# Reordering of the context-token transposes, their evacuations and the norm-factor broadcast in the opening phase, with the PSUM evacuations shared out between two engines

A Trainium2 kernel in Tile, reviewed for correctness before it was run.

## The reference

~~~python
import jax, jax.numpy as jnp
from jax import lax
import numpy as np
D_MODEL = 1024
BATCH = 1
SEQ = 512
DEPTH = 1
CTX_LEN = 256
GRID_W = 64
N_SUB = 3
N_MOD = 3 * N_SUB
FFN_HIDDEN = 2816
GLA_HEADS = 4
GLA_DK = 128
GLA_DV = 256
GLA_KEY = GLA_HEADS * GLA_DK
GLA_VAL = GLA_HEADS * GLA_DV
GLA_RANK = 16
GLA_TAU = 16.0
GLA_CHUNK = 64
LRU_WIDTH = 1024
LRU_BLOCKS = 8
LRU_BW = LRU_WIDTH // LRU_BLOCKS
LRU_C = 8.0
CONV_K = 4
EPS = 1e-6
IN_SIZES = (GLA_KEY, GLA_KEY, GLA_VAL, GLA_VAL, GLA_RANK, GLA_RANK,
            LRU_WIDTH, LRU_WIDTH, D_MODEL, D_MODEL)
IN_WIDTH = 2 * GLA_KEY + 2 * GLA_VAL + 2 * GLA_RANK + 2 * LRU_WIDTH + 2 * D_MODEL
kernel_name = "hybrid_gla_rglru_macaron_prefix_block"
def rmsnorm(x, w):
    xf = x.astype(jnp.float32)
    y = xf * lax.rsqrt(jnp.mean(xf * xf, axis=-1, keepdims=True) + EPS)
    return (y * w.astype(jnp.float32)).astype(x.dtype)
def modulate(h, w, shift, scale):
    return rmsnorm(h, w) * (1.0 + scale) + shift
def swiglu(u, wi, wo):
    gate, up = jnp.split(u @ wi, 2, axis=-1)
    return (jax.nn.silu(gate) * up) @ wo
def ffn_half(t, m, s, nw, wi, wo):
    u = modulate(t, nw, m[3 * s], m[3 * s + 1])
    return t + 0.5 * m[3 * s + 2] * swiglu(u, wi, wo)
def flip(t):
    return jnp.flip(t, axis=1)
def dwconv_centred(t, w, b):
    L = t.shape[1]
    left = CONV_K // 2
    tp = jnp.pad(t, ((0, 0), (left, CONV_K - 1 - left), (0, 0)))
    out = b
    for j in range(CONV_K):
        out = out + tp[:, j:j + L] * w[j]
    return out
def gla_chunk(q, k, v, log_a, s0, strict):
    Bn, T, H, DK = q.shape
    DV = v.shape[-1]
    n = T // GLA_CHUNK
    q = q.reshape(Bn, n, GLA_CHUNK, H, DK)
    k = k.reshape(Bn, n, GLA_CHUNK, H, DK)
    v = v.reshape(Bn, n, GLA_CHUNK, H, DV)
    b = jnp.cumsum(log_a.reshape(Bn, n, GLA_CHUNK, H, DK), axis=2)
    b_last = b[:, :, -1:]
    q_dec = q * jnp.exp(b)
    k_inv = k * jnp.exp(-b)
    k_end = k * jnp.exp(b_last - b)
    scores = jnp.einsum('bnihd,bnjhd->bnhij', q_dec, k_inv)
    mask = jnp.tril(jnp.ones((GLA_CHUNK, GLA_CHUNK), dtype=bool), -1 if strict else 0)
    scores = jnp.where(mask, scores, 0.0)
    o_intra = jnp.einsum('bnhij,bnjhe->bnihe', scores, v)
    def step(s, inp):
        qd, ke, vv, bl = inp
        o = jnp.einsum('bihd,bhde->bihe', qd, s)
        s = s * jnp.exp(bl)[..., None] + jnp.einsum('bjhd,bjhe->bhde', ke, vv)
        return s, o
    xs = (jnp.moveaxis(q_dec, 1, 0), jnp.moveaxis(k_end, 1, 0),
          jnp.moveaxis(v, 1, 0), jnp.moveaxis(b_last[:, :, 0], 1, 0))
    s_fin, o_inter = lax.scan(step, s0, xs)
    o = o_intra + jnp.moveaxis(o_inter, 0, 1)
    return o.reshape(Bn, T, H, DV), s_fin
def rglru_scan(xc, w_r, b_r, w_i, b_i, lam, h0):
    Bn, T, W = xc.shape
    xb = xc.reshape(Bn, T, LRU_BLOCKS, LRU_BW)
    r = jax.nn.sigmoid(jnp.einsum('btnc,ncd->btnd', xb, w_r).reshape(Bn, T, W) + b_r)
    i = jax.nn.sigmoid(jnp.einsum('btnc,ncd->btnd', xb, w_i).reshape(Bn, T, W) + b_i)
    log_a = -LRU_C * r * jax.nn.softplus(-lam)
    a = jnp.exp(log_a)
    u = jnp.sqrt(-jnp.expm1(2.0 * log_a)) * (i * xc)
    def combine(e1, e2):
        a1, b1 = e1
        a2, b2 = e2
        return a1 * a2, a2 * b1 + b2
    a_cum, h_zero = lax.associative_scan(combine, (a, u), axis=1)
    h = a_cum * h0[:, None] + h_zero
    return h, h[:, -1]
def token_mixer(proj, conv_fn, init, lp, need_out):
    (fup, fb, gnorm_w, conv_w, conv_b, lru_wr, lru_br, lru_wi, lru_bi, lru_lam,
     w_out_gla, w_out_lru, w_o) = lp
    dt = proj.dtype
    split_idx = [int(s) for s in np.cumsum(IN_SIZES)[:-1]]
    q, k, v, g, fd_f, fd_b, xl, yl, ga, gb = jnp.split(proj, split_idx, axis=-1)
    Bn, T, _ = proj.shape
    f32 = jnp.float32
    def heads(t, d):
        return t.astype(f32).reshape(Bn, T, GLA_HEADS, d)
    qh = heads(q, GLA_DK) * (GLA_DK ** -0.5)
    kh = heads(k, GLA_DK)
    vh = heads(v, GLA_DV)
    la_f = heads(jax.nn.log_sigmoid(fd_f @ fup[0] + fb[0]), GLA_DK) / GLA_TAU
    la_b = heads(jax.nn.log_sigmoid(fd_b @ fup[1] + fb[1]), GLA_DK) / GLA_TAU
    s_f0, s_b0, h_f0, h_b0 = init
    o_f, s_f = gla_chunk(qh, kh, vh, la_f, s_f0, False)
    o_b, s_b = gla_chunk(flip(qh), flip(kh), flip(vh), flip(la_b), s_b0, True)
    xc = conv_fn(xl, conv_w, conv_b).astype(f32)
    hf, h_f = rglru_scan(xc, lru_wr[0], lru_br[0], lru_wi[0], lru_bi[0], lru_lam[0], h_f0)
    hb, h_b = rglru_scan(flip(xc), lru_wr[1], lru_br[1], lru_wi[1], lru_bi[1], lru_lam[1], h_b0)
    states = (s_f, s_b, h_f, h_b)
    if not need_out:
        return None, states
    o = o_f + flip(o_b)
    o = rmsnorm(o, gnorm_w) * jax.nn.silu(heads(g, GLA_DV))
    y_gla = o.reshape(Bn, T, GLA_VAL).astype(dt) @ w_out_gla
    y_lru = ((hf + flip(hb)).astype(dt) * jax.nn.gelu(yl)) @ w_out_lru
    merged = jax.nn.sigmoid(ga) * y_gla + jax.nn.sigmoid(gb) * y_lru
    return merged @ w_o, states
def setup_inputs(seed: int = 0) -> dict:
    key = jax.random.key(seed)
    ks = jax.random.split(key, 32)
    nrm = jax.random.normal
    D = D_MODEL
    p = (jax.random.uniform(ks[25], (DEPTH, 2, LRU_WIDTH), minval=0.9, maxval=0.999)) ** (1.0 / LRU_C)
    return {
        "x": nrm(ks[0], (BATCH, SEQ, D)),
        "c": nrm(ks[1], (BATCH, D)),
        "ctx": nrm(ks[2], (BATCH, CTX_LEN, D)),
        "c_ctx": nrm(ks[3], (D,)),
        "w_ada": nrm(ks[4], (DEPTH, D, N_MOD * D)) * (0.5 * D ** -0.5),
        "b_ada": nrm(ks[5], (DEPTH, N_MOD * D)) * 0.02,
        "norm_w": 1.0 + 0.05 * nrm(ks[6], (DEPTH, N_SUB, D)),
        "ffn1_wi": nrm(ks[7], (DEPTH, D, 2 * FFN_HIDDEN)) * D ** -0.5,
        "ffn1_wo": nrm(ks[8], (DEPTH, FFN_HIDDEN, D)) * FFN_HIDDEN ** -0.5,
        "ffn2_wi": nrm(ks[9], (DEPTH, D, 2 * FFN_HIDDEN)) * D ** -0.5,
        "ffn2_wo": nrm(ks[10], (DEPTH, FFN_HIDDEN, D)) * FFN_HIDDEN ** -0.5,
        "w_in": nrm(ks[11], (DEPTH, D, IN_WIDTH)) * D ** -0.5,
        "gla_fup": nrm(ks[12], (DEPTH, 2, GLA_RANK, GLA_KEY)) * GLA_RANK ** -0.5,
        "gla_fb": nrm(ks[13], (DEPTH, 2, GLA_KEY)) * 0.1,
        "gla_norm_w": 1.0 + 0.05 * nrm(ks[14], (DEPTH, GLA_DV)),
        "conv_w": nrm(ks[15], (DEPTH, CONV_K, LRU_WIDTH)) * CONV_K ** -0.5,
        "conv_b": nrm(ks[16], (DEPTH, LRU_WIDTH)) * 0.02,
        "lru_wr": nrm(ks[17], (DEPTH, 2, LRU_BLOCKS, LRU_BW, LRU_BW)) * LRU_BW ** -0.5,
        "lru_br": nrm(ks[18], (DEPTH, 2, LRU_WIDTH)) * 0.02,
        "lru_wi": nrm(ks[19], (DEPTH, 2, LRU_BLOCKS, LRU_BW, LRU_BW)) * LRU_BW ** -0.5,
        "lru_bi": nrm(ks[20], (DEPTH, 2, LRU_WIDTH)) * 0.02,
        "lru_lam": jnp.log(p) - jnp.log1p(-p),
        "w_out_gla": nrm(ks[21], (DEPTH, GLA_VAL, D)) * GLA_VAL ** -0.5,
        "w_out_lru": nrm(ks[22], (DEPTH, LRU_WIDTH, D)) * LRU_WIDTH ** -0.5,
        "w_o": nrm(ks[23], (DEPTH, D, D)) * D ** -0.5,
        "final_norm_w": 1.0 + 0.05 * nrm(ks[24], (D,)),
    }
def reference(x, c, ctx, c_ctx, w_ada, b_ada, norm_w, ffn1_wi, ffn1_wo, ffn2_wi, ffn2_wo,
              w_in, gla_fup, gla_fb, gla_norm_w, conv_w, conv_b, lru_wr, lru_br, lru_wi,
              lru_bi, lru_lam, w_out_gla, w_out_lru, w_o, final_norm_w):
    Bn, T, _ = x.shape
    rows = T // GRID_W
    def lat_conv(t, w, b):
        return dwconv_centred(t.reshape(Bn * rows, GRID_W, t.shape[-1]), w, b).reshape(Bn, T, t.shape[-1])
    f32 = jnp.float32
    zero_init = (jnp.zeros((Bn, GLA_HEADS, GLA_DK, GLA_DV), f32),
                 jnp.zeros((Bn, GLA_HEADS, GLA_DK, GLA_DV), f32),
                 jnp.zeros((Bn, LRU_WIDTH), f32),
                 jnp.zeros((Bn, LRU_WIDTH), f32))
    h, hc = x, ctx
    for l in range(DEPTH):
        last = l == DEPTH - 1
        mod = (jax.nn.silu(c) @ w_ada[l] + b_ada[l]).reshape(Bn, N_MOD, 1, D_MODEL)
        mod_c = (jax.nn.silu(c_ctx) @ w_ada[l] + b_ada[l]).reshape(N_MOD, D_MODEL)
        lat_m = [mod[:, j] for j in range(N_MOD)]
        ctx_m = [mod_c[j] for j in range(N_MOD)]
        lp = (gla_fup[l], gla_fb[l], gla_norm_w[l], conv_w[l], conv_b[l], lru_wr[l], lru_br[l],
              lru_wi[l], lru_bi[l], lru_lam[l], w_out_gla[l], w_out_lru[l], w_o[l])
        h = ffn_half(h, lat_m, 0, norm_w[l, 0], ffn1_wi[l], ffn1_wo[l])
        hc = ffn_half(hc, ctx_m, 0, norm_w[l, 0], ffn1_wi[l], ffn1_wo[l])
        uc = modulate(hc, norm_w[l, 1], ctx_m[3], ctx_m[4]) @ w_in[l]
        yc, ctx_states = token_mixer(uc, dwconv_centred, zero_init, lp, not last)
        u = modulate(h, norm_w[l, 1], lat_m[3], lat_m[4]) @ w_in[l]
        y, _ = token_mixer(u, lat_conv, ctx_states, lp, True)
        h = h + lat_m[5] * y
        h = ffn_half(h, lat_m, 2, norm_w[l, 2], ffn2_wi[l], ffn2_wo[l])
        if not last:
            hc = hc + ctx_m[5] * yc
            hc = ffn_half(hc, ctx_m, 2, norm_w[l, 2], ffn2_wi[l], ffn2_wo[l])
    return rmsnorm(h, final_norm_w)
_drawn_inputs = setup_inputs
def setup_inputs(seed=0):
    import zlib
    import numpy as np
    out = dict(_drawn_inputs(seed))
    spreads = {}
    factors = {'gla_fup': 3.137,
     'gla_fb': 8.0,
     'gla_norm_w': 8.0,
     'lru_br': 64.0,
     'lru_bi': 37.34,
     'conv_b': 3.064}
    for name, (base, spread) in spreads.items():
        noise = np.random.default_rng([zlib.crc32(name.encode()), seed]).standard_normal(out[name].shape)
        drawn = base * np.exp(spread * noise) if base else spread * noise
        out[name] = __import__('jax').numpy.asarray(drawn.astype(out[name].dtype))
    for name, factor in factors.items():
        out[name] = (out[name] * factor).astype(out[name].dtype)
    return out
~~~

## The kernel before

This version deadlocked:

~~~text
DeadlockException: Deadlock detected!
Tile sm_69_416 (needed by I-417, InstMatmult from kernel.py::676) is waiting for a slot of tag 'sm' of pool 'ps_1' (bufs=8); all of that tag's slots are held by sm_36_284, sm_37_285, sm_44_313, sm_45_314, sm_62_388, sm_63_393, sm_65_402, sm_66_407.
Tile raw_111_781 (needed by I-782, InstDMACopy from kernel.py::92) is waiting for a slot of tag 'raw' of pool 'ring1' (bufs=3); all of that tag's slots are held by raw_110_779, raw_51_338, raw_71_445.
If the tiles on a line above must be live at the same time, raise bufs= for their tag or give some of them another tag.
  line 1752, in kernel: with _tile.TileContext(nc) as tc:
~~~

Parts that the change does not touch are left out, as marked.

~~~python
from contextlib import ExitStack, contextmanager
from itertools import chain, cycle
import concourse.bass as bass
import concourse.tile as tile
from concourse import mybir
from concourse.masks import make_identity
from concourse._compat import with_exitstack
F32 = mybir.dt.float32
F32R = mybir.dt.float32r
I32 = mybir.dt.int32
AF = mybir.ActivationFunctionType
ALU = mybir.AluOpType
AX = mybir.AxisListType
PSUM = bass.MemoryType.PSUM
ORDERED = (mybir.EngineType.PE, mybir.EngineType.Activation, mybir.EngineType.DVE)
P = 128
D = 1024
KT = D // P
SEQ = 512
CTX = 256
TOK = SEQ + CTX
HID = 2816
HM = HID // P
HEADS = 4
DK = 128
DV = 256
CH = 64
TAU = 16.0
EPS = 1e-6
O_Q, O_K, O_V, O_G, O_FD, O_XL, O_YL, O_GA, O_GB = 0, 512, 1024, 2048, 3072, 3104, 4128, 5152, 6176
class Block:
    def __init__(self, ctx, tc, a):
        self.tc, self.nc, self.a = tc, tc.nc, a
        pool = lambda name, bufs=1, **k: ctx.enter_context(tc.tile_pool(name=name, bufs=bufs, **k))
# ... lines 35 to 44 left out
    def psum(self, pairs):
        self.banks.close()
        self.pairs = pairs
        pool = lambda n: self.banks.enter_context(self.tc.tile_pool(name=self.n("ps"), bufs=n, space=PSUM, reuse_waits="tile"))
# ... lines 49 to 51 left out
    def big(self):
        return self.ps.tile([P, 1024], F32, tag="mm", name=self.n("mm"))
    def small(self):
        return self.pss.tile([P, 512], F32, tag="sm", name=self.n("sm"))
# ... lines 56 to 70 left out
    def in_order(self):
# ... lines 72 to 75 left out
        for i in traced[n:]:
            e = i.engine
            if e in ORDERED:
                if e in last:
                    self.tc.add_manual_dep(i, last[e], mybir.DependencyInfo(mybir.DependencyClass.NoSync, mybir.DependencyReason.DATA),
                                           reason="in_order")
                last[e] = i.name
    def load_raw(self, parts, kts):
        out = []
        for k in range(0, kts, 4):
            n = min(4, kts - k)
            pool, bufs = next(self.raw_pools)
            raw = pool.tile([P, 4, 256], F32, tag="raw", name=self.n("raw"), bufs=bufs)
# ... lines 89 to 95 left out
    def ring(self):
        pool, bufs = next(self.piece_pools)
        t = lambda k: pool.tile([P, 512], F32R, tag="w" + k, name=self.n("w" + k), bufs=bufs)
# ... lines 99 to 145 left out
    def piece_items(self, part):
        raws = {}
        w, r0, c0, w_cols = part
        def load(k):
            if k not in raws:
                pool, bufs = next(self.raw_pools)
                raws[k] = pool.tile([P, 4, 256], F32, tag="raw", name=self.n("raw"), bufs=bufs)
# ... lines 153 to 164 left out
    def kept_item(self, parts):
        def room():
            return tuple(self.kept.tile([P, 512], F32R, tag="k" + k, name=self.n("k" + k), bufs=8) for k in "hl")
# ... lines 168 to 189 left out
    def half_items(self, w, r0, c0):
        nc, st = self.nc, {}
        a = lambda k, m: st["raw"][k][:, :, m * P : (m + 1) * P]
        def sub(x, y, op=ALU.subtract):
            t = self.sp.tile([P, 4, P], F32, tag="ws", name=self.n("ws"), bufs=self.sums)
# ... lines 195 to 212 left out
    def half_sums(self, kt, x0, x1, last=None):
        nc, T = self.nc, self.T
        V = nc.vector
# ... lines 216 to 228 left out
    def half_gemm(self, N, out, fill):
        nc = self.nc
        banks = []
        t = self.tmp.tile([P, N], F32, tag="hu", name=self.n("hu"), bufs=2)
# ... lines 233 to 275 left out
    def columns(self, g, parts):
# ... lines 277 to 279 left out
        rows = g.tile([n, P], F32, name=f"rows_{name}")
        cols = self.const.tile([P, n], F32, name=f"cols_{name}")
        at, out = 0, {}
        for k, ap in parts:
            nc.sync.dma_start(out=rows[at : at + ap.shape[0], :], in_=ap)
            out[k] = cols[:, at : at + ap.shape[0]]
            at += ap.shape[0]
        def turn():
            ps = self.small()
            nc.tensor.transpose(ps[:, :n], rows, self.ident[:n, :n])
            nc.vector.tensor_copy(cols, ps[:, :n])
        return out, turn
    def setup(self):
        nc, a, c = self.nc, self.a, self.const
        self.ident = c.tile([P, P], F32, name="ident")
        make_identity(nc, self.ident)
        self.ones = c.tile([P, P], F32, name="ones")
        nc.vector.memset(self.ones, 1.0)
        v, turn = self.columns(self.tmp, (
            ("c", a["c"].rearrange("o (k p) -> (o k) p", p=P)),
            ("cc", a["c_ctx"].rearrange("(k p) -> k p", p=P)),
            ("b_ada", a["b_ada"].rearrange("o (k p) -> (o k) p", p=P)),
            ("nw", a["norm_w"].rearrange("o s (k p) -> (o s k) p", p=P)),
        ))
        turn()
        self.b_ada, self.nw = v["b_ada"], v["nw"]
        nc.vector.tensor_scalar(out=self.nw, in0=self.nw, scalar1=-0.5, scalar2=None, op0=ALU.mult)
        self.cs = c.tile([P, KT, 2], F32, name="cs")
        self.cs4 = c.tile([P, KT, 4], F32R, name="cs4")
# ... lines 309 to 314 left out
        self.pairs4 = c.tile([4, 2], F32, name="pairs4")
        nc.vector.tensor_tensor(out=self.pairs4, in0=self.ident[:4, 0:4:2], in1=self.ident[:4, 1:4:2], op=ALU.add)
        self.ones_r = c.tile([P, 2], F32R, name="ones_r")
        nc.vector.tensor_copy(self.ones_r, self.ones[:, 0:2])
        self.mod = c.tile([P, 9, 2, KT], F32, name="mod")
        self.amul = c.tile([P, 3, 2, KT], F32, name="amul")
    def setup_rest(self):
        a = self.a
        v, turn = self.columns(self.tmp, (
            ("fb", a["gla_fb"].rearrange("o s (k p) -> (o s k) p", p=P)),
            ("gnw", a["gla_norm_w"].rearrange("o (k p) -> (o k) p", p=P)),
# ... lines 326 to 332 left out
        for k, t in v.items():
            setattr(self, k, t)
        return turn
    def masks(self):
        nc, c = self.nc, self.const
        jm = c.tile([P, P], I32, name="jm")
# ... lines 339 to 341 left out
    def lru_scales(self):
        nc, c = self.nc, self.const
        V = nc.vector
        K = 2 * KT
        y, e, m, f, g = (c.tile([P, K], F32, name=k) for k in ("sy", "se", "sm_", "sf", "sg"))
        self.s1 = c.tile([P, K], F32, name="s1")
        self.s2 = c.tile([P, K], F32, name="s2")
        self.s1n = c.tile([P, K], F32, name="s1n")
# ... lines 350 to 361 left out
        N = 9
# ... lines 363 to 379 left out
    def ada_parts(self, raw, k):
        t = [self.ap.tile([P, 4, 256], F32R, tag="aw" + j, name=self.n("aw" + j), bufs=3) for j in "hl"]
# ... lines 382 to 396 left out
    def ada_rows(self, ps):
        n = ps.shape[0]
        rows = self.tmp.tile([4, 256], F32, tag="arow", name=self.n("arow"), bufs=2)
# ... lines 400 to 417 left out
    def ada_load(self, chunk, t, k, bufs=2):
        raw = self.tmp.tile([P, 2, 256], F32, tag="apiece", name=self.n("apiece"), bufs=bufs)
# ... lines 420 to 431 left out
    def ada_split(self, w=SEQ, bufs=1):
        return [self.tmp.tile([P, w], F32R, tag="acc" + k, name=self.n("a" + k), bufs=bufs) for k in "hl"]
    def ada_raw(self, c, t):
        raw = self.ap.tile([P, KT, 256], F32, tag="araw", name=self.n("araw"), bufs=3)
# ... lines 436 to 438 left out
    def ada_gate(self):
        nc, g = self.nc, self.tmp
        raws, parts, cols = [], [], None
        for n in range(18):
            if 0 < n < 17:
# ... lines 444 to 453 left out
                if k == 3:
                    rows = g.tile([4, 256], F32, tag="arow", name=self.n("arow"), bufs=1)
# ... lines 456 to 475 left out
    def ada_sum(self, acc, ns, dst, r0):
# ... lines 477 to 483 left out
        row = g.tile([4, SEQ], F32, tag="ar", name=self.n("ar"), bufs=1)[:1, :w]
# ... lines 485 to 497 left out
    def ada_rest(self, jobs, extra=None, bufs=2):
# ... lines 499 to 501 left out
        rows = g.tile([32, P], F32, tag="rows", name=self.n("rows"), bufs=1)[:n]
# ... lines 503 to 510 left out
        for r, (c, t) in enumerate(jobs):
            acc = g.tile([P, 1 if late else 2, 256], F32, tag="acc", name=self.n("acc"), bufs=1)
# ... lines 513 to 521 left out
            yield
        turn = self.setup_rest() if extra else None
        while todo:
            yield
# ... lines 526 to 529 left out
        if extra:
            turn()
            self.masks()
            self.lru_scales()
# ... lines 534 to 543 left out
    def modmul(self, i, s0, s1, k0=0, k1=KT):
        self.nc.vector.scalar_tensor_tensor(
            out=self.amul[:, i, s0:s1, k0:k1], in0=self.mod[:, 3 * i + 1, s0:s1, k0:k1], scalar=1.0,
            in1=self.nw[:, None, i * KT + k0 : i * KT + k1].to_broadcast([P, s1 - s0, k1 - k0]), op0=ALU.add, op1=ALU.mult)
    def tt(self, shape, dt=F32):
        t = (self.tmpb or self.tmp).tile([P, self.tw], dt, tag="t", name=self.n("t"), bufs=self.tb)
        n = 1
        for k in shape:
            n *= k
        return t[:, :n]
    def sq_acc(self, kt, s, t0=0, w=None):
        nc = self.nc
        w = (SEQ, CTX)[s] if w is None else w
        if kt == 0 and (s, t0) not in self.ssq:
            self.ssq[s, t0] = self.tmp.tile([P, w], F32, tag=f"ssq{s}_{t0}", name=self.n("ssq"), bufs=1)
        acc = self.ssq[s, t0]
        h = (self.h_l, self.h_c)[s][:, kt, t0 : t0 + w]
        dst = acc if kt == 0 else self.tt([w])
        nc.scalar.activation(dst, h, AF.Square)
        if kt:
            (nc.vector if kt == KT - 1 or s else nc.gpsimd).tensor_tensor(out=acc, in0=acc, in1=dst, op=ALU.add)
    def rstd_bcast(self, src, w, mean, out):
        nc = self.nc
        ps = self.small()
        nc.tensor.matmul(ps[:, :w], self.ones, src, start=True, stop=True)
        self.rstd(ps[:, :w], w, mean, out)
    def table(self, name, after):
        with self.tc.issue_after(after.ins):
            self.nc.scalar.preload_act_table_set(name)
    def log_exp(self, after):
        self.table("natural_log_exp_and_others", after)
    def in_turn(self, ins):
        if self.turn is not None:
            self.after(ins, self.turn)
        self.turn = ins
    def after(self, ins, first):
        self.tc.add_manual_dep(ins.ins, first.ins.name,
                               mybir.DependencyInfo(mybir.DependencyClass.NoSync, mybir.DependencyReason.DATA), reason="in_turn")
    def rstd(self, ps, w, mean, out):
        nc = self.nc
        m, t = self.tt([w]), self.tt([w])
        self.means = nc.vector.tensor_scalar(out=m, in0=ps, scalar1=1.0 / mean, scalar2=EPS, op0=ALU.mult, op1=ALU.add)
        nc.scalar.activation(t, m, AF.Ln)
        self.exps = nc.scalar.activation(out, t, AF.Exp, scale=-0.5)
        nc.vector.tensor_tensor(out=m, in0=m, in1=out, op=ALU.mult)
        nc.vector.tensor_tensor(out=m, in0=m, in1=out, op=ALU.mult)
        nc.vector.scalar_tensor_tensor(out=out, in0=m, scalar=3.0, in1=out, op0=ALU.subtract, op1=ALU.mult)
    def modulate(self, i, s, t0=0, w=None, xs=None):
        w = (SEQ, CTX)[s] if w is None else w
        R = self.ssq[s, t0]
        self.rstd_bcast(R, w, D, R)
        for kt in range(KT):
            x = xs and xs[kt]
            b = self.modulate_tile(i, s, kt, t0, w, R, x)
            if xs:
                self.nc.scalar.activation(x, x, AF.Identity, bias=b)
    paired = (0, 4, 1, 5, 2, 6, 3, 7)
    def modulate_tile(self, i, s, kt, t0, w, R, x=None):
        nc = self.nc
        sl = slice(t0, t0 + w)
        h = (self.h_l, self.h_c)[s][:, kt, sl]
        hi = (self.ul_hi, self.uc_hi)[s][:, kt, sl]
        lo = (self.ul_lo, self.uc_lo)[s][:, kt, sl]
        t = self.tt([w]) if x is None else x
        b = self.mod[:, 3 * i, s, kt : kt + 1]
        if kt in ((2, 5, 7) if i == 2 else ()) and x is None:
            nc.gpsimd.tensor_tensor(out=t, in0=h, in1=R, op=ALU.mult)
            nc.scalar.activation(t, t, AF.Identity, bias=b, scale=self.amul[:, i, s, kt : kt + 1])
            nc.scalar.copy(hi, t)
            nc.gpsimd.tensor_tensor(out=lo, in0=t, in1=hi.bitcast(F32), op=ALU.subtract)
            return
        nc.vector.scalar_tensor_tensor(out=t, in0=h, scalar=self.amul[:, i, s, kt : kt + 1], in1=R, op0=ALU.mult, op1=ALU.mult)
        self.high = nc.scalar.activation(hi, t, AF.Identity, bias=b)
        self.mark = nc.vector.scalar_tensor_tensor(out=lo, in0=t, scalar=b, in1=hi.bitcast(F32), op0=ALU.add, op1=ALU.subtract)
        return b
    def begin(self, left, side, token_pool, sums_pool, sums):
        nc, a, g = self.nc, self.a, self.tmp
        V = nc.vector
        self.setup()
        xin = []
        def load(xp, t):
            xin.append(xp.tile([P, D], F32, name=f"xin{t}"))
            nc.sync.dma_start(out=xin[t], in_=a[("x", "ctx")[t // 4]][0][t % 4 * P : (t % 4 + 1) * P, :])
        raw, part, rows, cols = {}, {}, {}, {}
        ss, m, r = (g.tile([P, 8], F32, name="s" + k) for k in "smr")
        R = g.tile([P, TOK], F32, name="R0")
        xs = self.xs = {}
        def get(*k):
            raw[k] = self.ada_raw(*k)
        def halves(*k):
            part.setdefault(k, []).append(self.ada_parts(raw[k], len(part.get(k, ()))))
        def mapped(*k):
            rows[k] = self.ada_first(part.get(k, raw[k]))
        def taken(*k):
            rows[k] = self.ada_rows(rows[k])
        def turned(*k):
            cols[k] = self.ada_turn(rows[k])
        def added(*k):
            self.ada_bias(*k, cols[k])
        def square(out, t, c, sl=slice(0, D)):
            nc.scalar.activation(out, xin[t][:, sl], AF.Square, accum_out=ss[:, c : c + 1])
        turns = {}
        def turn(t, k):
            ps = turns[t, k] = self.small()
            for kt in range(4):
                nc.tensor.transpose(ps[:, kt * P : (kt + 1) * P], xin[t][:, (4 * k + kt) * P : (4 * k + kt + 1) * P], self.ident)
        def keep(t, k):
            dst = (self.h_l, self.h_c)[t // 4][:, 4 * k : 4 * k + 4, t % 4 * P : (t % 4 + 1) * P]
            v = turns[t, k].rearrange("p (k n) -> p k n", n=P)
            if t % 2:
                nc.scalar.copy(dst, v)
            else:
                V.tensor_copy(dst, v)
        def power(t0, n):
            s = slice(t0, t0 + n)
            V.tensor_scalar(out=m[:, s], in0=ss[:, s], scalar1=1.0 / D, scalar2=EPS, op0=ALU.mult, op1=ALU.add)
            nc.scalar.activation(r[:, s], m[:, s], AF.Ln)
            nc.scalar.activation(r[:, s], r[:, s], AF.Exp, scale=-0.5)
        def factors(t0, n, pool):
            s = slice(t0, t0 + n)
            V.tensor_tensor(out=m[:, s], in0=m[:, s], in1=r[:, s], op=ALU.mult)
            V.tensor_tensor(out=m[:, s], in0=m[:, s], in1=r[:, s], op=ALU.mult)
            V.scalar_tensor_tensor(out=r[:, s], in0=m[:, s], scalar=3.0, in1=r[:, s], op0=ALU.subtract, op1=ALU.mult)
            out = []
            for t in range(n):
                out.append(pool.tile([P, P], F32, tag="dg", name=self.n("dg"), bufs=n))
                V.tensor_scalar(out=out[t], in0=self.ident, scalar1=r[:, t0 + t : t0 + t + 1], scalar2=None, op0=ALU.mult)
            return out
        def spread(t0, dgs):
            ps = self.small()
            n = len(dgs)
            for t, dg in enumerate(dgs):
                nc.tensor.matmul(ps[:, t * P : (t + 1) * P], self.ones, dg, start=True, stop=True)
            nc.scalar.copy(R[:, t0 * P : (t0 + n) * P], ps[:, : n * P])
        at = slice(0, SEQ), slice(SEQ, TOK)
        bias = lambda s, kt: self.mod[:, 0, s, kt : kt + 1]
        def normed(s, kt):
            if kt not in xs:
                xs[kt] = self.act.tile([P, TOK], F32, tag="a" + "hl"[kt // 4], name=self.n("x"), bufs=4)
            h = (self.h_l, self.h_c)[s][:, kt, :]
            V.scalar_tensor_tensor(out=xs[kt][:, at[s]], in0=h, scalar=self.amul[:, 0, s, kt : kt + 1], in1=R[:, at[s]], op0=ALU.mult, op1=ALU.mult)
        def high(s, kt):
            nc.scalar.activation(self.u_hi[:, kt, at[s]], xs[kt][:, at[s]], AF.Identity, bias=bias(s, kt))
        def low(s, kt):
            V.scalar_tensor_tensor(out=self.u_lo[:, kt, at[s]], in0=xs[kt][:, at[s]], scalar=bias(s, kt),
                                   in1=self.u_hi[:, kt, at[s]].bitcast(F32), op0=ALU.add, op1=ALU.subtract)
        def biased(s, kt):
            x = xs[kt][:, at[s]]
            nc.scalar.activation(x, x, AF.Identity, bias=bias(s, kt))
        banks, w = {}, ({}, {})
        def bank(n, s):
            if (n, s) not in banks:
                if s:
                    b = self.small()
                    banks[n, s] = [b[:, j * CTX : (j + 1) * CTX] for j in range(2)]
                else:
                    banks[n, s] = [self.small() for _ in range(2)]
            return banks[n, s]
        def products(n, s, *kts):
            for kt in kts:
                if kt // 2 not in w[n]:
                    w[n][kt // 2] = self.next_w()
                self.gemm([(bank(n, s)[j], w[n], j * P, P) for j in range(2)], [(0, *self.useg(s)[1:])], order=[kt], shared=s == 1)
        def done(n):
            for _ in range(n):
                self.done_w()
        araw = ExitStack()
        self.ap = araw.enter_context(left("araw"))
        xs_pool = ExitStack()
        cp = xs_pool.enter_context(left("xctx"))
        xl_pool = ExitStack()
        xp = xl_pool.enter_context(side("xin"))
        sq = xp.tile([P, D], F32, name="sq")
        get(1, 0)
        get(0, 0)
        for t in range(4):
            load(xp, t)
        self.early[0](0)
        get(1, 2)
        self.early[1](0)
        self.rests = []
        with self.in_order():
            mapped(1, 0)
            for t in range(4):
                square(sq, t, t)
            get(0, 2)
            for t in range(4, 6):
                load(cp, t)
            taken(1, 0)
            mapped(0, 0)
            get(1, 1)
            power(0, 4)
            taken(0, 0)
            turn(0, 0)
            turn(1, 0)
            turned(1, 0)
            turn(2, 0)
            turn(3, 0)
            turned(0, 0)
            dgs = factors(0, 4, xp)
            keep(1, 0)
            self.fetch(1)
            keep(3, 0)
            keep(0, 0)
            keep(2, 0)
            spread(0, dgs)
            added(1, 0)
            added(0, 0)
            for t in range(4):
                turn(t, 1)
            mapped(1, 2)
            xl_pool.close()
            token_pool()
            keep(1, 1)
            for kt in range(2):
                normed(0, kt)
                high(0, kt)
            low(0, 0)
            self.rest()
            low(0, 1)
            self.fetch(1)
            self.rest()
            products(0, 0, 0, 1)
            get(0, 1)
            keep(3, 1)
            halves(0, 2)
            halves(0, 2)
            taken(1, 2)
            keep(0, 1)
            keep(2, 1)
            self.rest(2)
            products(1, 0, 0)
            turned(1, 2)
            added(1, 2)
            products(1, 0, 1)
            self.fetch(2)
            self.early[0](1)
            get(1, 3)
            self.rest(2)
            mapped(0, 2)
            junk = self.small()
            for t in range(4, 6):
                for k in range(2):
                    square(junk, t, t + 2 * k, slice(k * 512, (k + 1) * 512))
            V.tensor_tensor(out=ss[:, 4:6], in0=ss[:, 4:6], in1=ss[:, 6:8], op=ALU.add)
            power(4, 2)
            dgs = factors(4, 2, cp)
            halves(1, 1)
            halves(1, 1)
            taken(0, 2)
            self.rest(2)
            for t in range(4, 6):
                for k in range(2):
                    turn(t, k)
                if t == 4:
                    turned(0, 2)
                    added(0, 2)
            for kt in range(4, 6):
                normed(0, kt)
            spread(4, dgs)
            for kt in range(4, 6):
                high(0, kt)
            for k in range(2):
                keep(5, k)
            low(0, 4)
            low(0, 5)
            for k in range(2):
                keep(4, k)
            mapped(1, 1)
            self.early[1](1)
            get(0, 3)
            taken(1, 1)
            products(0, 0, 4, 5)
            products(1, 0, 4, 5)
            halves(0, 1)
            halves(0, 1)
            for k in (0, 4):
                for kt in (k, k + 1):
                    normed(1, kt)
                    high(1, kt)
                for kt in (k, k + 1):
                    low(1, kt)
            self.rest(2)
            self.fetch(2)
            self.rest(2)
            for kt in (0, 4):
                for s in range(2):
                    biased(s, kt)
            for kt in range(2):
                for n in range(2):
                    products(n, 1, kt)
            done(2)
            mapped(0, 1)
            xs_pool.close()
            sums_pool(0, araw)
            rests, self.rests = self.rests, None
            sums(0, 0)
            self.rests = rests
            turned(1, 1)
            taken(0, 1)
            added(1, 1)
            products(0, 1, 4)
            products(1, 1, 4)
            turned(0, 1)
            added(0, 1)
            for kt in range(2, 4):
                normed(0, kt)
                high(0, kt)
                low(0, kt)
            products(0, 1, 5)
            products(1, 1, 5)
            done(2)
            halves(1, 3)
            halves(1, 3)
            self.rest(2)
            halves(0, 3)
            self.rest()
            products(0, 0, 2, 3)
            for kt in range(2, 4):
                normed(1, kt)
                high(1, kt)
            for kt in range(2, 4):
                low(1, kt)
            mapped(1, 3)
            taken(1, 3)
            halves(0, 3)
            self.rest()
            products(1, 0, 2, 3)
            self.fetch(2)
            self.rest(2)
            mapped(0, 3)
            turned(1, 3)
            added(1, 3)
            taken(0, 3)
            for kt in (1, 5):
                for s in range(2):
                    biased(s, kt)
            sums_pool(1, araw)
            products(0, 1, 2)
            products(1, 1, 2)
            turned(0, 3)
            added(0, 3)
            for kt in range(6, 8):
                normed(0, kt)
                high(0, kt)
                low(0, kt)
            products(0, 1, 3)
            products(1, 1, 3)
            done(2)
            for kt in range(6, 8):
                normed(1, kt)
                high(1, kt)
            for kt in range(6, 8):
                low(1, kt)
            self.rests = None
            self.fetch(2)
            sums(1, 0)
        def last(evac_gate, evac_up):
            with self.in_order():
                for kt in (2, 6, 3, 7):
                    for s in range(2):
                        biased(s, kt)
                products(0, 0, 6, 7)
                products(0, 1, 6, 7)
                sums(2, 0)
                both = lambda n: zip(bank(n, 0), bank(n, 1))
                gs = [evac_gate(x) for x in both(0)]
                sums(3, 0)
                products(1, 0, 6, 7)
                products(1, 1, 6, 7)
                self.budget = None
                done(2)
                for s, x in zip(gs, both(1)):
                    evac_up(s, x)
                for kt in range(4):
                    sums(kt, 1)
        return last
# ... lines 921 to 937 left out
    def ffn(self, i, first, tail, fillers, after, between, tail_pool):
        nc = self.nc
        ctx = i == 0
        W = TOK if ctx else SEQ
        N = W // 2
# ... lines 943 to 945 left out
        def silu():
            return self.tmp.tile([P, W], F32, tag="s", name=self.n("s"), bufs=2 if ctx else 3)
        def keep(s):
            acts.append([self.act.tile([P, W], F32R, tag="a" + k, name=self.n("a" + k), bufs=bufs) for k in "hl"])
# ... lines 950 to 956 left out
        def evac_up(s, pu):
            for k, u in zip((0, SEQ), pu):
                w = min(SEQ, W - k)
                c = s[:, k : k + w]
                nc.vector.tensor_tensor(out=c, in0=c, in1=u[:, :w], op=ALU.mult)
            keep(s)
        def half_pair(m):
            ss = [silu(), silu()]
# ... lines 965 to 969 left out
            def up(i, j, c=None):
                if c is None:
                    return self.tmp.tile([P, N], F32, tag="c", name=self.n("c"), bufs=3)
                nc.vector.tensor_tensor(out=at(i, j), in0=at(i, j), in1=c, op=ALU.mult)
                if j == 1:
                    keep(ss[i])
            every = (1, 4) if m > 4 or not ctx else range(m == 2, 7)
            self.half_gemm(N, gate, lambda j: fill() if j in every and m > 2 else None)
# ... lines 978 to 1026 left out
    def sums_both(self, kt, part):
        N = TOK // 2
        V, T = self.nc.vector, self.T
# ... lines 1030 to 1042 left out
    def first_latent(self, evac_gate, evac_up):
# ... lines 1044 to 1051 left out
        R = self.ssq[0, N]
# ... lines 1053 to 1058 left out
        for kt in self.paired:
            x = self.tmp.tile([P, N], F32, tag="x", name=self.n("x"), bufs=8)
# ... lines 1061 to 1070 left out
        self.T[3] = [[self.x0p.tile([P, N], F32R, tag="x0", name=self.n("T3"), bufs=KT) for _ in range(2)] for _ in range(4)]
# ... lines 1072 to 1077 left out
    def gate_weights(self, tmp):
        nc = self.nc
        raw = tmp.tile([P, 2, 512], F32, tag="fur", name="fur", bufs=1)
        th = tmp.tile([96, 2, 512], F32R, tag="fut", name="fut", bufs=1)
        self.fu = self.gx.tile([P, 2, 512], F32R, name="fu")
# ... lines 1083 to 1108 left out
    def log_gate(self, hd, d):
# ... lines 1110 to 1114 left out
        e = g.tile([P, TOK], F32, tag="lg_e", name=self.n("lge"), bufs=1)
        b = g.tile([P, TOK], F32, tag="lg_b", name=self.n("lgb"), bufs=2)
# ... lines 1117 to 1127 left out
    def decays(self, d, b, q, k):
        nc, g = self.nc, self.tmp
        NP = TOK // P
        mid, end = (CH - 1, P - 1) if d == 0 else (CH, 0)
        f = g.tile([P, 3, NP], F32, tag="df", name=self.n("df"), bufs=2)
# ... lines 1133 to 1135 left out
        e = g.tile([P, 3, NP], F32, tag="de", name=self.n("de"), bufs=2)
# ... lines 1137 to 1139 left out
        km = g.tile([P, TOK], F32, tag="km", name=self.n("km"), bufs=2)
        qm = self.tmpb.tile([P, SEQ], F32, tag="qm", name=self.n("qm"), bufs=2)
# ... lines 1142 to 1146 left out
    def gla_q(self, ps):
        q = self.tmp.tile([P, SEQ], F32, tag="q", name=self.n("q"), bufs=1)
        self.nc.scalar.mul(q, ps[:, :SEQ], DK ** -0.5)
        return q
    def gla_k(self, ps):
        k = self.tmp.tile([P, TOK], F32, tag="k", name=self.n("k"), bufs=1)
# ... lines 1153 to 1157 left out
    def gla_v(self, then):
        nc, g = self.nc, self.tmp
        w = self.next_w()
        v = self.tmpb.tile([P, 6, DV], F32, tag="v", name=self.n("v"), bufs=1)
# ... lines 1162 to 1173 left out
    def gla_g(self, ps=None):
        nc, g = self.nc, self.tmp
        gs = self.tmpb.tile([P, 2, SEQ], F32, tag="gs", name=self.n("gs"), bufs=1)
# ... lines 1177 to 1191 left out
    def gla_inner(self, dec, v):
# ... lines 1193 to 1195 left out
        for d in range(2):
            km = dec[d][1]
            kt_[d] = g.tile([P, 5, DK], F32, tag="ktok", name=self.n("ktok"), bufs=2)
# ... lines 1199 to 1208 left out
        pm = self.tmpb.tile([P, 4, P], F32, tag="pm", name=self.n("pm"), bufs=1)
# ... lines 1210 to 1213 left out
        for n in range(5):
            for d in range(2):
# ... lines 1216 to 1219 left out
                s = g.tile([P, DV], F32, tag=f"st{d}", name=self.n("st"), bufs=2)
                if cur[d] is None:
                    nc.vector.tensor_scalar(out=s, in0=ps[:, :DV], scalar1=ee, scalar2=None, op0=ALU.mult)
                else:
                    x = g.tile([P, DV], F32, tag=f"sx{d}", name=self.n("sx"), bufs=1)
# ... lines 1225 to 1227 left out
                if n >= 1:
                    nxt = order[d][n + 1] if n < 4 else (3, 0)[d]
                    sm = self.tmpb.tile([P, DV], F32, tag=f"sm{d}", name=self.n("smid"), bufs=4)
# ... lines 1231 to 1233 left out
    def gla_outer(self, hd, dec, v, gs, pm, states, meanwhile=iter(())):
# ... lines 1235 to 1249 left out
        R = self.tt([SEQ])
# ... lines 1251 to 1272 left out
    def gla(self):
        nc = self.nc
        self.cmask = self.gx.tile([P, TOK + 2], F32, name="cmask")
# ... lines 1276 to 1278 left out
        self.gnw2 = self.gx.tile([P, 2], F32, name="gnw2")
        nc.vector.tensor_scalar(out=self.gnw2, in0=self.gnw, scalar1=-0.5, scalar2=None, op0=ALU.mult)
        for hd in range(HEADS):
            if hd == 0:
                q, k, gs, fd = self.head0
                self.x3 = self.gx.tile([P, TOK], F32R, name="x3")
# ... lines 1285 to 1313 left out
    def split_tile(self, tag, src, n=KT):
        hi = self.tmp.tile([P, SEQ], F32R, tag=tag + "h", name=self.n(tag), bufs=n)
        lo = self.tmp.tile([P, SEQ], F32R, tag=tag + "l", name=self.n(tag), bufs=n)
# ... lines 1317 to 1359 left out
    def lru_gate_w(self, blk):
        nc, g = self.nc, self.tmp
        raw = g.tile([P, 4, P], F32, tag="gwr", name=self.n("gwr"), bufs=1)
        hi = g.tile([P, 4, P], F32R, tag="gwh", name=self.n("gwh"), bufs=1)
        lo = g.tile([P, 4, P], F32R, tag="gwl", name=self.n("gwl"), bufs=1)
# ... lines 1365 to 1368 left out
    def conv(self, ps, b):
        nc, g = self.nc, self.tmp
        xc = g.tile([P, TOK], F32, tag="xc", name=self.n("xc"), bufs=2)
# ... lines 1372 to 1374 left out
        for j in (0, 1, 3):
            o = j - 2
            a0, a1 = max(0, -o), max(0, o)
            for x, y in ((ps[:, :SEQ].rearrange("p (r t) -> p r t", t=CH), xc[:, :SEQ].rearrange("p (r t) -> p r t", t=CH)),
                         (ps[:, SEQ:TOK].rearrange("p (r t) -> p r t", r=1), xc[:, SEQ:TOK].rearrange("p (r t) -> p r t", r=1))):
                L = x.shape[2]
                dst = y[:, :, a0 : L - a1]
                nc.vector.scalar_tensor_tensor(out=dst, in0=x[:, :, a0 + o : L - a1 + o], scalar=w(j), in1=dst, op0=ALU.mult, op1=ALU.add)
        hi = g.tile([P, TOK], F32R, tag="xch", name=self.n("xch"), bufs=1)
        lo = g.tile([P, TOK], F32R, tag="xcl", name=self.n("xcl"), bufs=1)
        self.split(hi, lo, xc)
        return xc, hi, lo
    def lru_gates(self, b, xh, xl):
# ... lines 1388 to 1390 left out
        for d in range(2):
            pair = []
            for j, bias in ((0, self.br), (1, self.bi)):
# ... lines 1394 to 1399 left out
                t = g.tile([P, TOK], F32, tag="ri"[j] + "g", name=self.n("rg"), bufs=4)
# ... lines 1401 to 1406 left out
    def lru_decay(self, blocks):
        nc, g = self.nc, self.tmp
        st = []
        for b, xc, gates in blocks:
            for d in range(2):
                r, i = gates[d]
                c = d * KT + b
                th = g.tile([P, TOK], F32, tag="th", name=self.n("th"), bufs=4)
                e2 = g.tile([P, TOK], F32, tag="e2", name=self.n("e2"), bufs=1)
# ... lines 1416 to 1434 left out
    def gate_a(self, w, m):
# ... lines 1436 to 1438 left out
        s = self.tmp.tile([P, SEQ], F32, tag="sga", name=self.n("sga"), bufs=1)
# ... lines 1440 to 1484 left out
    def gate_b(self, whole=False):
        nc = self.nc
        w = self.next_w()
        for j in range(2):
            ps = self.big()
            self.gemm([(ps, w, j * P, P)], self.lat)
            s = self.sg.tile([P, SEQ], F32, tag="sgb", name=self.n("sgb"), bufs=6)
# ... lines 1492 to 1497 left out
    def merge(self, fillers):
# ... lines 1499 to 1503 left out
        for t in range(4):
            w = self.next_w()
            for j in range(2):
# ... lines 1507 to 1512 left out
                hi = self.zp.tile([P, SEQ], F32R, tag="z", name=f"mh{m}", bufs=KT)
                lo = self.mix.tile([P, SEQ], F32R, tag="g", name=f"ml{m}", bufs=KT)
# ... lines 1515 to 1524 left out
    def out_proj(self, mg):
# ... lines 1526 to 1529 left out
        for t0 in (0, SEQ // 2):
# ... lines 1531 to 1533 left out
            for t in range(4):
# ... lines 1535 to 1551 left out
                if t0 and t == 0:
                    self.x0 = [self.x0p.tile([P, w], F32, tag="x0", name=self.n("x0"), bufs=KT) for _ in range(KT)]
                    self.modulate(2, 0, 0, w, self.x0)
            if t0 == 0:
                self.ssq[0, w] = self.x0p.tile([P, w], F32, name="ssq_2")
# ... lines 1557 to 1567 left out
    def finish(self, s, t0, w):
# ... lines 1569 to 1583 left out
        for t in range(n):
            for k in range(2):
                o = self.tmp.tile([P, 512], F32, tag=("oo", "s")[k], name=self.n("oo"), bufs=2 + k)
# ... lines 1587 to 1591 left out
    def rstd_cols(self, ps, nt, mean, pool):
        nc = self.nc
        m, r, t = (pool.tile([P, 8], F32, tag=f"rs{k}", name=self.n("rs"), bufs=2)[:, :nt] for k in range(3))
# ... lines 1595 to 1632 left out
    def run(self, ctx, dump=None):
        nc, tc = self.nc, self.tc
        dump = dump or (lambda *k: None)
        pool = lambda name: tc.tile_pool(name=name, bufs=1, reuse_waits="tile")
        right = ctx.enter_context(ExitStack())
        rpool = lambda name: right.enter_context(tc.tile_pool(name=name, bufs=1, reuse_waits="tile", side="right"))
        side = lambda name: tc.tile_pool(name=name, bufs=1, reuse_waits="tile", side="right")
        self.ssq = {}
        self.turn = self.tmpb = None
        self.tw, self.tb = SEQ, 2
        self.h_l = self.pers.tile([P, KT, SEQ], F32, name="h_l")
        self.hg = self.const.tile([P, 2, KT], F32, name="hg")
# ... lines 1645 to 1648 left out
        with pool("ctxp") as cp, pool("act1") as self.act:
            self.h_c = cp.tile([P, KT, CTX], F32, name="h_c")
            N = TOK // 2
            self.sums = 4
            def token_pool():
                up = rpool("u1")
                self.u_hi, self.u_lo = (up.tile([P, KT, TOK], F32R, name="u_" + k) for k in ("hi", "lo"))
                self.ul_hi, self.ul_lo, self.uc_hi, self.uc_lo = (
                    u[:, :, c] for c in (slice(0, SEQ), slice(SEQ, TOK)) for u in (self.u_hi, self.u_lo))
            with pool("load") as self.tmp:
                self.T = [[None] * 4 for _ in range(4)]
                def sums_pool(i, araw):
# ... lines 1661 to 1663 left out
                    for kt in (2 * i, 2 * i + 1):
                        self.T[0][kt] = [u[:, kt, N:] for u in (self.u_hi, self.u_lo)]
                        for k in range(1, 4):
                            self.T[k][kt] = [tp.tile([P, N], F32R, name=f"T{k}{kt}{j}") for j in "hl"]
# ... lines 1668 to 1670 left out
            with ExitStack() as st:
                self.tmp = st.enter_context(pool("ffn1"))
                def tail_pool():
# ... lines 1674 to 1677 left out
                    cp = self.ucp.enter_context(tc.tile_pool(name="uc", bufs=1, reuse_waits="tile", side="right"))
                    self.ul_hi, self.ul_lo = (up.tile([P, KT, SEQ], F32R, name="ul_" + k) for k in ("hi", "lo"))
                    self.uc_hi, self.uc_lo = (cp.tile([P, KT, CTX], F32R, name="uc_" + k) for k in ("hi", "lo"))
# ... lines 1681 to 1689 left out
        with pool("mix") as self.mix:
            self.zg = [self.mix.tile([P, SEQ], F32, tag="g", name=f"zg{k}", bufs=KT) for k in range(KT)]
# ... lines 1692 to 1704 left out
            with pool("zlp") as zp:
                self.zl = [zp.tile([P, SEQ], F32, tag="z", name=f"zl{k}", bufs=KT) for k in range(KT)]
# ... lines 1707 to 1722 left out
        with pool("act2") as self.act, pool("ffn2") as self.tmp:
            N = SEQ // 2
            self.T = [[[self.tmp.tile([P, N], F32R, name=f"T{k}{kt}{j}") for j in "hl"] for kt in range(4)] for k in range(3)] + [None]
# ... lines 1726 to 1728 left out
_NAMES = ["x", "c", "ctx", "c_ctx", "w_ada", "b_ada", "norm_w", "ffn1_wi", "ffn1_wo", "ffn2_wi", "ffn2_wo",
# ... lines 1730 to 1734 left out
_INS = _NAMES
_OUTS = [((1, 512, 1024), "float32")]
def kernel(**inputs):
# ... lines 1738 to 1744 left out
    for name in _INS:
        a = _np.ascontiguousarray(inputs[name])
        arrays[f"in_{name}_dram"] = a
        args.append(nc.dram_tensor(f"in_{name}_dram", a.shape, _mybir.dt.from_np(a.dtype), kind="ExternalInput").ap())
    for i, (shape, dtype) in enumerate(_OUTS):
        dt = _mybir.dt.from_np(_np.dtype(dtype))
        args.append(nc.dram_tensor(f"out_{i}_dram", shape, dt, kind="ExternalOutput").ap())
# ... lines 1752 to 1757 left out
~~~

## The change

The opening phase transposes the context rows into PSUM, copies them to `h_c`, and broadcasts the context norm factors into `R`, while the first FFN products already hold PSUM banks. The change interleaves transposes and evacuations so that banks come back before the broadcast needs one. It also splits each context row tile's two evacuations between the Scalar and Vector engines. The latent work for k-tiles 4 and 5 is woven between these steps to keep the engines busy.

~~~diff
--- before.py
+++ after.py
@@ -649,9 +649,9 @@
                 nc.tensor.transpose(ps[:, kt * P : (kt + 1) * P], xin[t][:, (4 * k + kt) * P : (4 * k + kt + 1) * P], self.ident)
         def keep(t, k):
             dst = (self.h_l, self.h_c)[t // 4][:, 4 * k : 4 * k + 4, t % 4 * P : (t % 4 + 1) * P]
             v = turns[t, k].rearrange("p (k n) -> p k n", n=P)
-            if t % 2:
+            if (t + k * (t > 3)) % 2:
                 nc.scalar.copy(dst, v)
             else:
                 V.tensor_copy(dst, v)
         def power(t0, n):
@@ -791,25 +791,25 @@
             halves(1, 1)
             halves(1, 1)
             taken(0, 2)
             self.rest(2)
-            for t in range(4, 6):
-                for k in range(2):
-                    turn(t, k)
-                if t == 4:
-                    turned(0, 2)
-                    added(0, 2)
-            for kt in range(4, 6):
-                normed(0, kt)
+            turn(4, 0)
+            turn(4, 1)
+            turned(0, 2)
+            turn(5, 0)
+            keep(4, 1)
+            added(0, 2)
+            keep(4, 0)
+            normed(0, 4)
+            keep(5, 0)
             spread(4, dgs)
-            for kt in range(4, 6):
-                high(0, kt)
-            for k in range(2):
-                keep(5, k)
+            turn(5, 1)
+            high(0, 4)
+            normed(0, 5)
+            high(0, 5)
             low(0, 4)
             low(0, 5)
-            for k in range(2):
-                keep(4, k)
+            keep(5, 1)
             mapped(1, 1)
             self.early[1](1)
             get(0, 3)
             taken(1, 1)
~~~

## The check

The check is the build for the chip, then a run in the instruction-level simulator with its race detector on. The run must end, and the outputs must be finite and agree with the reference within bounds. The ways it can end:

A. it passes
B. a data race: two accesses to the same memory (SBUF, PSUM or DRAM) that nothing orders, a PSUM bank conflict among them
C. a semaphore race: a wait that different increments can meet, or an increment or clear that is not ordered with a wait and can change what the wait sees
D. deadlock or hang: instructions wait on each other for ever, whether the build finds the cycle, the simulator stops, or the run times out
E. NaN or inf turns up in an output or on the way
F. wrong values: finite, but they differ from the reference by more than the check allows
G. a read of memory that was never written or still holds another tile's data, or an access out of bounds
H. the build refuses the kernel: no space, an operand or instruction that the hardware rules do not allow, or a check of the builder such as low-precision accumulation
I. the chip stops the program with an error

## The review, before the run

**PSUM slots, where the earlier version stopped.** Tag `sm` has 8 slots.
- The message names the holders. sm_36/37 and sm_44/45 are `bank(0,0)` and `bank(1,0)`, which live until `last`. sm_62/63/65/66 are the four context turns.
- The one missing number, 64, is the tile of `turned(0, 2)`. 67 and 68 are the two `xs` tiles of `normed`, and 69 is `spread`.
- The old order needed a ninth slot. All `keep` calls stood behind `high` or `low`, and those stood behind the `spread` copy on ACT.

**New count.**
- After `turn(4, 0)`, `turn(4, 1)`, `turned(0, 2)` and `turn(5, 0)`, the load is 4 banks + 2 + 1 + 1 = 8. This is exactly full.
- The `mapped(0, 2)` tile and `junk` must be free by then. `taken(0, 2)` and the squares precede this point, and neither appears among the old holders.
- `keep(4, 1)`, `added(0, 2)`, `keep(4, 0)` and `keep(5, 0)` then free four slots, none of them waiting on `spread`.
- `spread(4, dgs)` and `turn(5, 1)` take two, giving at most 6.

**Engine order under `in_order`.**
- PE: turn 4/0, turn 4/1, turned, turn 5/0, spread, turn 5/1, then `mapped(1, 1)`.
- ACT: `keep(4, 1)` since (4+1)%2=1, `keep(5, 0)` since 5%2=1, the `spread` copy, `high(0, 4)`, `high(0, 5)`.
- DVE: `added(0, 2)`, `keep(4, 0)`, `normed(0, 4)`, `normed(0, 5)`, two `low`, then `keep(5, 1)` since (5+1)%2=0.
- Every cross-engine edge points backwards in program order, so there is no cycle. Latent tiles have `t > 3` false and keep their old engine choice.

**Data dependences.**
- `high(0, 4)` reads `mod[:, 0, 0, 4]`, written by `added(0, 2)`, which still comes first.
- `normed(0, 4)` reads `amul` completed by `added(1, 2)`, the latent `h_l` halves kept earlier, and `R[:, 0:512]` from `spread(0)`.
- `spread(4)` writes only `R[:, 512:768]`. Its `dgs` come from `factors(4, 2, cp)` above.
- `keep(5, 1)` is now last, but the first reader of `h_c` is `normed(1, 0)`, further down in the same DVE order. All four context halves are kept exactly once.
- `xctx` closes only after the last turn has been traced. Tile supplies the semaphores.

**Later slot peaks, never reached by the old build.**
- `bank(0,1)` and `bank(1,1)` add one tile each, giving 6 held.
- `mapped(0, 1)` makes 7 and `turned(1, 1)` makes 8. `taken(0, 1)` frees one before `turned(0, 1)`.
- `mapped(0, 3)` with `turned(1, 3)` also peaks at 8. It fits with no margin.

**The `raw` line of the message.** raw_51 (instruction 338) matches `early[0](1)`, and raw_71 (445) matches `early[1](1)`. Their consumers are weight splits traced behind the stuck point. raw_111 waiting on them is most plausibly a consequence and not a second cycle, because its DMA is a later prefetch. Some of that code is not shown.

**Other rings.** `aw` has 3 buffers. `mapped(0, 2)` precedes `halves(1, 1)` and `mapped(1, 1)` precedes `halves(0, 1)`. The second `halves(0, 3)` waits for `mapped(1, 3)`, which is traced first. `araw` with 3 buffers drains similarly.

**Numerics and legality.** The evacuations are fp32 PSUM-to-SBUF copies on ACT or DVE, both of which may read PSUM. The values do not change. `spread` writes 256 columns and reads back the same 256, so nothing unwritten is read.

**Least trust.** The stretch after `mapped(1, 1)` deserves the least. The earlier build never scheduled it fully, its PSUM peaks are exactly 8, and the raw ring has only three slots.

Chances: A 0.76, B 0.03, C 0.01, D 0.12, E 0.01, F 0.03, G 0.02, H 0.02, I 0.00.

Forecast: A

## The result

The version deadlocked.

~~~text
DeadlockException: Deadlock detected!
Tile ah_187_1163 (needed by I-1165, InstTensorCopy from kernel.py::61) is waiting for a slot of tag 'acch' of pool 'ffn1' (bufs=1); all of that tag's slots are held by ah_180_1135.
Tile apiece_192_1188 (needed by I-1189, InstDMACopy from kernel.py::421) is waiting for a slot of tag 'apiece' of pool 'ffn1' (bufs=2); all of that tag's slots are held by apiece_179_1133, apiece_186_1161.
Tile ah_130_904 (needed by I-906, InstTensorCopy from kernel.py::61) is waiting for a slot of tag 'ah' of pool 'act1' (bufs=4); all of that tag's slots are held by x_32_271, x_33_274, x_88_597, x_89_601.
Tile s_134_934 (needed by I-984, InstTensorTensor from kernel.py::233) is waiting for a slot of tag 's' of pool 'ffn1' (bufs=2); all of that tag's slots are held by s_120_849, s_121_852.
Tile raw_237_1374 (needed by I-1375, InstDMACopy from kernel.py::92) is waiting for a slot of tag 'raw' of pool 'ring1' (bufs=3); all of that tag's slots are held by raw_142_970, raw_169_1112, raw_170_1114.
Tile wh_159_1053 (needed by I-1055, InstTensorCopy from kernel.py::61) is waiting for a slot of tag 'wh' of pool 'ring1' (bufs=6); all of that tag's slots are held by wh_128_898, wh_138_950, wh_147_980, wh_150_999, wh_153_1016, wh_156_1033.
Tile ws_173_1120 (needed by I-1121, InstTensorTensor from kernel.py::195) is waiting for a slot of tag 'ws' of pool 'ws' (bufs=4); all of that tag's slots are held by ws_144_974, ws_145_976, ws_171_1116, ws_172_1118.
If the tiles on a line above must be live at the same time, raise bufs= for their tag or give some of them another tag.
  line 1752, in kernel: with _tile.TileContext(nc) as tc:
~~~

## The repair

A later version passed the same check. Against the failing version:

~~~diff
--- before.py
+++ after.py
@@ -903,25 +903,27 @@
                 for kt in (2, 6, 3, 7):
                     for s in range(2):
                         biased(s, kt)
                 products(0, 0, 6, 7)
                 products(0, 1, 6, 7)
                 sums(2, 0)
                 both = lambda n: zip(bank(n, 0), bank(n, 1))
                 gs = [evac_gate(x) for x in both(0)]
                 sums(3, 0)
+                for kt in range(2):
+                    sums(kt, 1)
                 products(1, 0, 6, 7)
                 products(1, 1, 6, 7)
                 self.budget = None
                 done(2)
                 for s, x in zip(gs, both(1)):
                     evac_up(s, x)
-                for kt in range(4):
+                for kt in range(2, 4):
                     sums(kt, 1)
         return last
     parts = ([(0, 4), (4, 8), (8, 12), (12, 14), (14, 18), (18, 22)], [], [(0, 8), (8, 16), (16, 22)])
     def ffn_items(self, i, wi, wo):
         items, held = [], []
         for k0, k1 in self.parts[i]:
             for m in range(k0, k1, 2):
                 cs = m * P, HID + m * P
                 if m:
~~~

## Which parts matter

Each of these was run through the same check:

- only the part of the repair at lines 912 to 912 (from `products(1, 0, 6, 7)`) of the failing version: deadlocked, as before
- only the part of the repair at lines 918 to 918 (from `for kt in range(4):`) of the failing version: was refused by the build ("  line 1752, in kernel: with _tile.TileContext(nc) as tc:")

## Why

The reordering in the change cured the PSUM stall: the new message has no line for tag `sm`. The build then reached a second slot cycle, at the end of `last`, in lines the change does not touch.

**The tag.** `normed` allocates `xs[kt]` with `tag="a" + "hl"[kt // 4]` and `bufs=4`. So `xs[0]` to `xs[3]` fill all four slots of `ah`, and `xs[4]` to `xs[7]` fill `al`. `keep(s)` takes its tiles from the same pool with `tag="a" + k`, one `ah` and one `al` per call.

The message says that `ah_130_904` waits for `ah` of `act1` (bufs=4), held by `x_32_271`, `x_33_274`, `x_88_597`, `x_89_601`. Only four `xs` tiles carry that tag, and `normed` first meets them in the order kt 0, 1, then 2, 3. The holders are therefore `xs[0]` to `xs[3]`.

**Code order in `last`.**
1. `gs` takes two `s` tiles.
2. The waiter comes after that: `evac_up(s, x)` runs twice, and each call ends in `keep(s)`.
3. What the holders still need comes after it: `for kt in range(4): sums(kt, 1)`.

An `ah` slot is free only when every accessor of its `xs` tile is done, and `sums(kt, 1)` evidently is one. The whole stretch is under `in_order()`, which chains PE, ACT and DVE instructions in traced order. `sums_both`, whose arguments `(kt, part)` fit the calls of `sums` and which is taken to be it, binds `V` to `nc.vector`, and `evac_up` multiplies on `nc.vector`. So the sums queue behind the evacuation, while the evacuation's copy waits for a slot that evidently only the sums release.

**The other lines of the message.** `s_134_934` waits for `s_120_849` and `s_121_852`. These fit the two tiles of `gs`, which the blocked split still needs. The `acch`, `apiece`, `raw`, `wh` and `ws` lines name later tiles. The repair changes no `bufs` and no tag, and the check passed, so those waits follow from that of `ah_130_904`.

**The repair.** It moves `sums(0, 1)` and `sums(1, 1)` ahead of `products(1, 0, 6, 7)`. Their inputs are ready there: `biased` for kt 0, 4 and 1, 5 ran in `begin`. Two `ah` slots come free, which is what two `keep` calls need. Two `al` slots must also come free. This fits if each sum pairs kt with kt + 4, as the `biased` order suggests. `sums(2, 1)` and `sums(3, 1)` may stay behind.

The part runs show that it is a move and that both halves are needed.
- With only the early calls added, `range(4)` still runs `sums(0, 1)` and `sums(1, 1)` after `evac_up`. The tiles keep a later reader, and the build deadlocked as before.
- With only `range(2, 4)`, the two sums are never made and the build refused the kernel. The text printed does not name the reason.

The repair cures the cycle. It makes the readers finish before the slots are needed, and it silences nothing.

**Not settled.** The bodies of `sums_both` and of the split at line 61 are left out. So the exact blocked instruction on DVE, and which `xs` tiles each sum reads, are inferred. Placing the two sums after `products` but before the `evac_up` loop is not run.

## On a chip

No program came out of the build, so nothing reached a chip. If the same order were emitted with hand-written waits and the sums sit on VectorE as inferred above, it should hang: the Trainium skill's page "PSUM — Partial Sum Buffer" says the VectorE queue is strict FIFO, so the sums could not pass the blocked evacuation (not run).

## The review in hindsight

The PSUM conclusion held: no `sm` line appears in the new message. Taking the old `raw` line for a consequence also fits, since a version passed with that ring untouched.

The miss is in coverage. The review wrote "Later slot peaks, never reached by the old build", and then counted only `sm` there. "Other rings" covered `aw` and `araw` alone. It was thus assumed that `act1` held no conflict past the old stop.

Two visible lines share a tag: `tag="a" + "hl"[kt // 4]` with `bufs=4` in `normed`, and `tag="a" + k` in the `keep(s)` of `ffn`. Four `xs` tiles fill `ah` before the first `keep(s)`. The next question is who reads `xs` last. `last` puts `sums(kt, 1)` after the `evac_up` loop, inside `in_order()`.

That `sums` reads `xs` lies in omitted lines and could not be proved. But `biased` rewrites every `xs[kt]` and no visible later line reads it, which points at `sums`.

The place of least trust, "The stretch after `mapped(1, 1)`", does extend over this code. Its first reason, that the earlier build never scheduled this stretch fully, was right. The other two, exact PSUM peaks and the raw ring, were not the cause.

## What to carry to other kernels

When a change clears one slot deadlock, treat everything behind the old stopping point as never scheduled, and count every tag there, not only the one that failed. Look for two allocation sites sharing a tag. If the first site fills all its slots, check for each slot the second site takes that some old tile's last access comes in code order before the write that needs the slot, wherever engine order is pinned. Moving a reader earlier frees the slot in time only if no later access to the same tile stays behind the waiting write, which agrees with the first part run.
